# A change to a kernel

A Trainium2 kernel in raw Bass. Each change is traced through the code before it is run; then its result is given, and at the end why.

## The inputs

From the reference program:

~~~python
D_MODEL = 1024
BATCH = 1
SEQ = 256
DEPTH = 2
HEAD_DIM = 64
GROUP_HEADS = 4
GROUP_WIDTH = GROUP_HEADS * HEAD_DIM
N_GROUPS = 4
MIX_WIDTH = N_GROUPS * GROUP_WIDTH
ROPE_THETA = 10000.0
EPS = 1e-6
Q_BLOCK = 128
NEG = -1e30
MLA_Q_RANK = 192
MLA_KV_RANK = 128
MLA_NOPE = 64
MLA_ROPE = 32
MLA_V = 64
MLA_QK = MLA_NOPE + MLA_ROPE
SWA_KV_HEADS = 2
WINDOW = 128
MOBA_BLOCK = 256
MOBA_TOPK = 3
D_FF = 2816
CONV_WIDTH = 3
PLE_DIM = 256
SB_COLS = 3 * GROUP_WIDTH
MLA_COLS = MLA_Q_RANK + MLA_KV_RANK + MLA_ROPE
SWA_COLS = GROUP_WIDTH + 2 * SWA_KV_HEADS * HEAD_DIM
MOBA_COLS = 3 * GROUP_WIDTH
OFF_SB = 0
OFF_MLA = OFF_SB + SB_COLS
OFF_SWA = OFF_MLA + MLA_COLS
OFF_MOBA = OFF_SWA + SWA_COLS
N_IN = OFF_MOBA + MOBA_COLS
kernel_name = 'hybrid_parallel_head_groups_block'
_drawn_inputs = setup_inputs
def setup_inputs(seed: int = 0) -> dict:
    key = jax.random.key(seed)
    ks = jax.random.split(key, 32)
    f32 = jnp.float32
    def nrm(k, shape, fan_in):
        return jax.random.normal(k, shape, f32) * (fan_in ** -0.5)
    def gain(k, shape):
        return 1.0 + 0.05 * jax.random.normal(k, shape, f32)
    L = DEPTH
    return {
        'x': jax.random.normal(ks[0], (BATCH, SEQ, D_MODEL), f32),
        'p': jax.random.normal(ks[1], (DEPTH, BATCH, SEQ, PLE_DIM), f32),
        'positions': jnp.tile(jnp.arange(SEQ, dtype=jnp.int32)[None, :], (BATCH, 1)),
        'attn_norm': gain(ks[2], (L, D_MODEL)),
        'w_in': nrm(ks[3], (L, D_MODEL, N_IN), D_MODEL),
        'mla_q_norm': gain(ks[4], (L, MLA_Q_RANK)),
        'mla_w_uq': nrm(ks[5], (L, MLA_Q_RANK, GROUP_HEADS * MLA_QK), MLA_Q_RANK),
        'mla_kv_norm': gain(ks[6], (L, MLA_KV_RANK)),
        'mla_w_ukv': nrm(ks[7], (L, MLA_KV_RANK, GROUP_HEADS * (MLA_NOPE + MLA_V)), MLA_KV_RANK),
        'mla_q_gain': gain(ks[8], (L, MLA_QK)),
        'mla_k_gain': gain(ks[9], (L, MLA_QK)),
        'swa_q_gain': gain(ks[10], (L, HEAD_DIM)),
        'swa_k_gain': gain(ks[11], (L, HEAD_DIM)),
        'swa_sinks': 0.5 * jax.random.normal(ks[12], (L, GROUP_HEADS), f32),
        'moba_q_gain': gain(ks[13], (L, HEAD_DIM)),
        'moba_k_gain': gain(ks[14], (L, HEAD_DIM)),
        'group_norm': gain(ks[15], (L, MIX_WIDTH)),
        'w_o': nrm(ks[16], (L, MIX_WIDTH, D_MODEL), MIX_WIDTH * 2 * DEPTH),
        'ffn_norm': gain(ks[17], (L, D_MODEL)),
        'w_up': nrm(ks[18], (L, D_MODEL, 2 * D_FF), D_MODEL),
        'conv_w': nrm(ks[19], (L, CONV_WIDTH, 2 * D_FF), CONV_WIDTH),
        'conv_b': 0.01 * jax.random.normal(ks[20], (L, 2 * D_FF), f32),
        'w_down': nrm(ks[21], (L, D_FF, D_MODEL), D_FF * 2 * DEPTH),
        'ple_proj': nrm(ks[22], (L, PLE_DIM, D_MODEL), PLE_DIM * 2 * DEPTH),
        'ple_gate': nrm(ks[23], (L, D_MODEL, D_MODEL), D_MODEL),
    }
def setup_inputs(seed=0):
    import zlib
    import numpy as np
    out = dict(_drawn_inputs(seed))
    spreads = {}
    factors = {'mla_q_norm': 4.667,
     'mla_q_gain': 4.278,
     'mla_k_gain': 4.526,
     'swa_q_gain': 4.066,
     'swa_k_gain': 4.485,
     'swa_sinks': 64.0,
     'moba_q_gain': 4.8,
     'moba_k_gain': 4.567,
     'conv_b': 8.0}
    for name, (base, spread) in spreads.items():
        noise = np.random.default_rng([zlib.crc32(name.encode()), seed]).standard_normal(out[name].shape)
        drawn = base * np.exp(spread * noise) if base else spread * noise
        out[name] = __import__('jax').numpy.asarray(drawn.astype(out[name].dtype))
    for name, factor in factors.items():
        out[name] = (out[name] * factor).astype(out[name].dtype)
    return out
~~~

## The kernel

This version passes the check below. Parts that the changes do not touch are left out, as marked.

~~~python
from contextlib import ExitStack
import numpy as np
import concourse.bass as bass
from concourse import mybir
F32 = mybir.dt.float32
F32R = mybir.dt.float32r
BF16 = mybir.dt.bfloat16
I32 = mybir.dt.int32
ALU = mybir.AluOpType
ACT = mybir.ActivationFunctionType
AX = mybir.AxisListType
P = 128
D = 1024
SEQ = 256
DEPTH = 2
TT = SEQ // P
KT = D // P
H = 4
HD = 64
# ... lines 20 to 23 left out
QR, KVR = 192, 128
NOPE, PE_DIM = 64, 32
QK = NOPE + PE_DIM
# ... lines 27 to 32 left out
MLA_COLS = QR + KVR + PE_DIM
# ... lines 34 to 37 left out
S_MLAQ, S_MLAK = 256, 256 + QK
# ... lines 39 to 42 left out
S_ROW = -(-S_ALL // 16) * 16
RING = 3
DEEP = 6
(M_MLA_A, M_MLA_B, M_SB_Q, M_SB_K, M_SB_V, M_MOBA_A, M_MOBA_B, M_SWA_A, M_SWA_B, M_MOBA_V
 ) = range(10)
WIN_PARTS = [(OFF_MLA, MLA_COLS, 0, KT // 2), (OFF_MLA, MLA_COLS, KT // 2, KT // 2),
# ... lines 49 to 54 left out
GATE_ROWS = [(0, 2), (2, 2), (4, 2), (6, 1), (7, 1)]
U_WO = len(WIN_PARTS)
U_PROJ = U_WO + len(WO_ROWS)
# ... lines 58 to 63 stand in the diff
def eights(s):
    return s - sum(f < s for f in SEVEN)
def unit_up(s, half):
    return U_FFN + 2 * s + half
WHOLE = (M_MLA_A, M_MLA_B, U_PROJ)
# ... lines 69 to 79 left out
SLOT = 2048
# ... lines 81 to 128 left out
AT_START, AT_MIDDLE, AT_GATE = (4, 5, 6, 7), (0, 1, 2, 3), (4, 5, 6, 7)
# ... lines 130 to 135 left out
def build(nc, x_in, p_cols, positions, w_in, w_uq, w_ukv, attn_cols, norm_gains,
          small_gains, w_o, w_up, conv_cols, w_down, ple_proj, ple_gate, out):
    with ExitStack() as ctx:
        def sb(name, shape, dt=F32):
            return ctx.enter_context(nc.sbuf_tensor(name, shape, dt))
        def sem(name):
            return ctx.enter_context(nc.semaphore(name))
        with nc.sbuf_tensor("raw", [P, DEEP, SLOT], F32) as raw:
            pass
        wl = sb("wl", [P, DEEP, SLOT], F32R)
# ... lines 146 to 160 left out
        with nc.sbuf_tensor("proj_h", [P, SLOT], F32R) as proj_h:
            pass
        hT = sb("hT", [P, KT, SEQ])
        with nc.sbuf_tensor("quarters", [P, 2, 1536], F32) as quarters:
# ... lines 165 to 170 left out
        with nc.sbuf_tensor("g_plain", [P, 2 * STEPS, 512], F32) as g_plain:
# ... lines 172 to 174 left out
        with nc.sbuf_tensor("g_late", [P, 2, STEPS - EARLY, 2, SEQ], F32R) as g_late:
# ... lines 176 to 178 left out
        with nc.sbuf_tensor("mT_r", [P, 2 * H * SEQ], F32R) as mT_r:
# ... lines 180 to 186 left out
        tmp = sb("tmp", [P, 1024])
        with nc.sbuf_tensor("pT_l", [P, 2, SEQ], F32R) as pT_l:
# ... lines 189 to 191 left out
        with nc.sbuf_tensor("a_high", [P, 2, 7 * P], F32R) as a_high:
            pass
        ng = sb("ng", [P, 2 * D])
        with nc.sbuf_tensor("uq_l", [P, 2, H * QK], F32R) as uq_l:
            pass
        uq = sb("uq", [P, 2, H * QK])
        with nc.sbuf_tensor("ukv_l", [P, H * 2 * HD], F32R) as ukv_l:
# ... lines 199 to 204 left out
        pr = sb("pr", [P, 2, TT, 512])
        with nc.sbuf_tensor("pb_r", [P, 1536], F32R) as pb_r:
            pass
        pb = sb("pb", [P, 1536])
        with nc.sbuf_tensor("pt_r", [P, 1536], F32R) as pt_r:
# ... lines 210 to 218 left out
        sg = sb("sg", [P, S_ROW])
        conv = sb("conv", [P, 4, 2 * FT])
        pos_i = sb("pos_i", [P, TT], I32)
        pos_f = sb("pos_f", [P, TT])
        st = sb("st", [P, ST_ALL])
        ps = ctx.enter_context(nc.psum_tensor("ps", [P, 8, 512], F32))
# ... lines 225 to 231 left out
        cT_h, cT_l = (a[:, 0:768].rearrange("p (k n) -> p k n", k=3) for a in (pb_r, pt_r))
# ... lines 233 to 239 left out
        hT_h, hT_l = hT_all[:, :, 0, :], hT_all[:, :, 1, :]
# ... lines 241 to 250 left out
        def quarter_highs(i):
            return (proj_h, pt_r)[i % 2][:, 0:1536]
        both_sums, minus_both = (qk_swa[:, 2 * a:2 * a + 2, :].rearrange("p k n -> p (k n)")
                                 for a in range(2))
        def mixed(high, g):
            return (gT_h if high else gT_l)[:, 0] if g == GROUP_ORDER[0] else (
                hT_h if high else hT_l)[:, 2 * g:2 * g + 2, :]
# ... lines 258 to 260 left out
        tmp2 = tmp[:].rearrange("p (t n) -> p t n", t=TT)
        raw_landed = [sem(f"raw_landed{n}") for n in range(DEEP)]
        h_made = sem("h_made")
# ... lines 264 to 270 stand in the diff
        consts_made = sem("consts_made")
        signs_made = sem("signs_made")
        rope_step, rope_arg, rope_sin = sem("rope_step"), sem("rope_arg"), sem("rope_sin")
        rope_done = sem("rope_done")
        dve_step, pool_step = sem("dve_step"), sem("pool_step")
        F = {name: sem(name) for name in PER_LAYER}
        block = ctx.enter_context(nc.Block())
        def load_small(eng, layer):
            eng.dma_start(sg[:, 0:S_ALL], small_gains[layer].partition_broadcast(P)
                          ).then_inc(F["sg_landed"], 16)
            eng.dma_start(uq[:, 0, :], w_uq[layer][0:P, :]).then_inc(F["uq_landed"], 16)
            for rows in (slice(0, QR - P), slice(QR - P, P)):
                eng.dma_start(uq[rows, 1, :], w_uq[layer][P:QR, :]).then_inc(F["uq2_landed"], 16)
# ... lines 284 to 286 left out
        def quarter(i):
            t, half = divmod(i, 2)
            return t, slice(half * 512, (half + 1) * 512)
        def stat(a, n=1):
            return st[:, a:a + n]
        def per_head(ap, width):
            return ap.unsqueeze(2).broadcast_to([P, ap.shape[1], width])
        def unit_done(eng, layer, u):
            eng.wait_ge(w_used, layer * UNITS + u + 1 + RING)
# ... lines 296 to 300 left out
        def ffn_lows(layer, u):
            n = STEPS - DVE_FROM
# ... lines 303 to 311 stand in the diff
                    slot, k = u % DEEP, src.shape[1]
                    if layer or u >= DEEP:
                        sp.wait_ge(w_used, layer * UNITS + u - DEEP + 1 + RING)
                    sp.dma_start(raw[:, slot, 0:COLS[u]].rearrange("p (k n) -> p k n", k=k),
                                 src).then_inc(raw_landed[slot], 16)
                def rows(w, k, n):
                    return w[layer][k * P:(k + n) * P, :].rearrange("(k p) n -> p k n", p=P)
                def load_up(s, half):
                    w = w_up[layer].rearrange("(k p) n -> p k n", p=P)
# ... lines 321 to 329 stand in the diff
                    load(rows(w_o, k, m), U_WO + n)
                load(rows(ple_proj, 0, 2), U_PROJ)
                for s in range(STEPS):
                    for half in range(2):
                        load_up(s, half)
                    if s == 2 and layer + 1 < DEPTH:
                        load_small(sp, layer + 1)
                for s in range(STEPS):
                    load(rows(w_down, 2 * s, 2), U_DOWN + s)
                for n, (k, m) in enumerate(GATE_ROWS):
                    load(rows(ple_gate, k, m), U_GATE + n)
            for i in range(4):
                t, c = quarter(i)
                sp.wait_ge(F["x_done"], 4 * (DEPTH - 1) + i + 1)
                sp.dma_start(out[0, t * P:(t + 1) * P, c], x[:, t, c]).then_inc(out_landed, 16)
            sp.wait_ge(out_landed, 16 * 4)
        @block.gpsimd
        def _(pool):
# ... lines 348 to 364 left out
            def chained(ins):
                steps[0] += 1
                ins.then_inc(pool_step, 1)
                pool.wait_ge(pool_step, steps[0])
            def mean(a, n, width):
                return pool.tensor_scalar(stat(a, n), stat(a, n), 1.0 / width, EPS, ALU.mult,
# ... lines 371 to 373 left out
            for layer in range(DEPTH):
                base = before(layer)
                def low(u, done=ffn_l_made):
                    slot, n = u % DEEP, COLS[u]
                    pool.wait_ge(h_made, highs(layer, u))
                    pool.tensor_tensor(wl[:, slot, 0:n], raw[:, slot, 0:n],
                                       w_high(u)[:, 0:n].bitcast(F32), ALU.subtract
                                       ).then_inc(done, 1)
                def x_root(n, t):
# ... lines 383 to 389 stand in the diff
                    pool.tensor_tensor(stat(ST_X + 6 + t), stat(ST_X + 4 + t), neg_half[:, 0:1],
                                       ALU.pow).then_inc(F["roots"], 1)
                def group_root(n):
                    pool.wait_ge(F["group_sq"], base["group_sq"] + TT * (n + 1))
                    chained(mean(ST_G + 4 * n, TT, GW))
                    inverse_root(ST_G + 4 * n, TT).then_inc(F["roots"], 1)
                def query_scale(rs, r, width):
                    pool.tensor_scalar(stat(rs, 8).rearrange("p (t h) -> p t h", t=TT), r,
                                       width ** -0.5, 0.0, ALU.mult, ALU.add
                                       ).then_inc(F["roots"], 1)
                def heads_root(a, kh, rs, n, group=None):
                    m = TT * (H + kh)
                    pool.wait_ge(F["sums_ready"], base["sums_ready"] + n)
                    chained(mean(a, m, HD))
# ... lines 404 to 464 left out
        def _(act):
            act.dma_start(gcol[:], attn_cols).then_inc(gcol_landed, 16)
            def x_square(i):
                t, c = quarter(i)
                return act.activation(hn[:, t, c], x[:, t, c], ACT.Square, scale=D ** -0.5,
                                      accum_out=stat(ST_X + i))
            for layer in range(DEPTH):
                base = before(layer)
                def high(u, halves=None):
                    slot, n, c = u % DEEP, COLS[u], 0
                    act.wait_ge(raw_landed[slot],
                                (layer * (UNITS // DEEP) + u // DEEP + 1) * 16)
                    last = u - RING
                    while last in WHOLE:
                        last -= RING
                    act.wait_ge(w_used, layer * UNITS + last + 1 + RING)
                    if halves:
                        c = n // 2
                        act.activation(w_high(u)[:, 0:c], raw[:, slot, 0:c], ACT.Copy
                                       ).then_inc(F[halves], 1)
                    act.activation(w_high(u)[:, c:n], raw[:, slot, c:n], ACT.Copy
                                   ).then_inc(h_made, 1)
                def x_high(n, banks, quarters=range(4)):
                    for k in quarters:
# ... lines 489 to 495 stand in the diff
                            src = ps[:, banks[k], :].rearrange("p (k n) -> p k n", k=4)
                        act.activation((hU_h if n == 4 else hT_h)[:, c[0], c[1]], src, ACT.Copy
                                       ).then_inc(F["xT_high"], 1)
                def latent_high(a, unit, layer, name):
                    n = COLS[unit]
                    act.wait_ge(raw_landed[unit], (layer * (UNITS // DEEP) + 1) * 16)
                    act.activation(a[:, 0:n], raw[:, unit, 0:n], ACT.Copy).then_inc(F[name], 1)
                def copied(dst, src, ready, n, done, **kw):
                    if ready == "unit":
                        unit_done(act, layer, n)
                    else:
                        act.wait_ge(F[ready], base[ready] + n)
                    act.activation(dst, src, ACT.Copy, **kw).then_inc(F[done], 1)
                def rooted(dst, src, t, name, n, done):
# ... lines 510 to 513 left out
                    act.activation(dst, src, ACT.Identity, scale=stat(ST_X + 6 + t)
                                   ).then_inc(F[done], 1)
# ... lines 516 to 549 left out
                def group_mix(n):
                    g = GROUP_ORDER[n]
                    copied(mixed(True, g),
                           ps[:, 7, :].rearrange("p (k n) -> p k n", k=2),
                           "groups_T", n + 1, "mix_ready")
                if layer:
                    x_high(0, AT_START, (0, 1))
                    act.wait_ge(F["x_done"], 4 * layer)
# ... lines 558 to 572 stand in the diff
                    for o, t in ((neg_tri_r, neg_tri), (neg_ones_r, neg_ones)):
                        act.activation(o[:], t[:], ACT.Copy).then_inc(signs_made, 1)
                act.dma_start(pT[:], p_cols[layer]).then_inc(F["p_landed"], 16)
# ... lines 576 to 578 left out
                for t in range(TT):
                    rooted(pr[:, 0, t, 0:MLA_COLS], ps[:, t, 0:MLA_COLS], t, "unit", M_MLA_B,
                           "pr_ready")
                for t in range(TT):
                    act.wait_ge(F["pr_ready"], base["pr_ready"] + t + 1)
                    act.activation(rot[:, t, 0:MLA_COLS], pr[:, 0, t, 0:MLA_COLS], ACT.Square
                                   ).then_inc(F["squared"], 1)
                act.wait_ge(F["uq_landed"], base["uq_landed"] + 16)
                act.wait_ge(F["uq2_landed"], base["uq2_landed"] + 32)
# ... lines 588 to 603 stand in the diff
                for t in range(TT):
                    copied(mq[:, t].rearrange("p h n -> p (h n)"), ps[:, 4 + 2 * t, 0:H * QK],
                           "mla_up", 1 + t, "mla_up_ready")
                    copied(pr[:, 0, t, :], ps[:, 5 + 2 * t, :], "lat_T", 2, "mla_up_ready")
                act.wait_ge(F["mla_up_ready"], base["mla_up_ready"] + 4)
                act.wait_ge(F["sums_ready"], base["sums_ready"] + 1)
                act.activation(rot[:, :, 0:H * QK], mq.rearrange("p t h n -> p t (h n)"),
                               ACT.Square).then_inc(F["squared"], 1)
                for t in range(TT):
                    act.activation(
                        tmp[:, t * 256:(t + 1) * 256].rearrange("p (h n) -> p h n", h=H),
                        mkv[:, t, :, 0:NOPE], ACT.Square).then_inc(F["squared"], 1)
# ... lines 616 to 637 left out
                act.activation(rot[:], pr[:, 1], ACT.Square).then_inc(F["squared"], 1)
# ... lines 639 to 693 left out
                act.wait_ge(raw_landed[U_PROJ % DEEP],
# ... lines 695 to 711 left out
                for i in range(4):
                    act.wait_ge(F["x_mid"], base["x_mid"] + i + 1)
                    x_square(i).then_inc(F["x_squared"], 1)
# ... lines 715 to 774 left out
                for s in range(DVE_FROM, STEPS):
                    if s in SEVEN:
                        act.wait_ge(F["w_sums"], base["w_sums"] + 4 * SEVEN.index(s) + 2)
# ... lines 778 to 792 left out
                for b in range(4):
# ... lines 794 to 800 left out
                    if layer + 1 < DEPTH and b:
                        act.wait_ge(F["x_done"], base["x_done"] + b)
                        x_square(b - 1).then_inc(F["x_squared"], 1)
        @block.tensor
        def _(pe):
            pe.sem_inc(w_used, RING)
# ... lines 807 to 811 left out
            for layer in range(DEPTH):
                base = before(layer)
                def unit(u):
                    if u in WHOLE:
                        pe.wait_ge(raw_landed[u % DEEP],
# ... lines 817 to 832 left out
                def project_tile(u, t, banks, col, quarters=None, part=None):
                    (slot, high), (_, w, k0, n) = unit(u), WIN_PARTS[u]
                    if quarters is not None:
                        pe.wait_ge(F["hT_ready"], base["hT_ready"] + 2 * t + quarters + 1)
                    for i in part or range(n):
                        k, c, tok = k0 + i, slice(i * w, (i + 1) * w), slice(t * P, (t + 1) * P)
                        o = ps[:, banks[t], col:col + w]
                        if u in WHOLE:
                            mm = pe.matmul(o, hT[:, k, tok], raw[:, slot, c], start=k == 0,
                                           stop=k == KT - 1, skip_group_check=True)
                        else:
                            mm = split_product(o, hT_h[:, k, tok], hT_l[:, k, tok],
                                               high[:, c], wl[:, slot, c], k == 0,
                                               k == KT - 1)
                    if t == TT - 1 and i == n - 1:
                        mm.then_inc(w_used, 1)
# ... lines 849 to 851 left out
                def project_T(u, bank, columns=range(2), blocks=range(KT), halves=False):
                    slot, high = (u % DEEP, w_high(u)) if halves else unit(u)
                    for j in columns:
                        for k in blocks:
                            c = slice(k * 256 + j * P, k * 256 + (j + 1) * P)
                            mm = split_product(ps[:, bank, j * 256:(j + 1) * 256],
                                               high[:, c], wl[:, slot, c], hT_h[:, k, :],
                                               hT_l[:, k, :], j == 0 and k == 0, k == KT - 1)
                    if j == 1 and k == KT - 1:
                        mm.then_inc(w_used, 1)
                def x_T(src, banks, ready, quarters=range(4)):
                    for k in quarters:
                        t, half = divmod(k, 2)
                        if ready:
                            pe.wait_ge(F[ready[0]], base[ready[0]] + ready[1] + k + 1)
# ... lines 867 to 873 stand in the diff
                                              src[:, t, c:c + P], ident[:])
                        mm.then_inc(F["xT_ready"], 1)
                def wide(u, n, k0, act_h, act_l, first, last, name=None):
                    slot, high = unit(u)
                    for b in range(4):
                        t, half = divmod(b, 2)
                        tok = slice(t * P, (t + 1) * P)
                        for k in range(n):
                            c = slice(k * D + half * 512, k * D + half * 512 + 512)
                            mm = split_product(ps[:, b, :],
                                               act_h[:, k0 + k, tok], act_l[:, k0 + k, tok],
                                               high[:, c], wl[:, slot, c],
# ... lines 886 to 888 left out
                    mm.then_inc(w_used, 1)
# ... lines 890 to 975 left out
                def o_turned(n, bank, order=PAIRED):
                    pe.wait_ge(F["o_copied"], base["o_copied"] + n + 1)
                    for t in range(TT):
                        o = ps[:, bank, t * GW:(t + 1) * GW].rearrange(
                            "p (a b n) -> p a b n", a=2, b=2)
                        for j in range(2):
                            mm = pe.transpose(o[:, :, j, :] if order == PAIRED else o[:, j],
# ... lines 983 to 989 stand in the diff
                            mm = pe.matmul(o, act[:, KT // 2 + i, tok],
# ... lines 991 to 1008 stand in the diff
                    name = "xT_low" if lows else "xT_high"
                    pe.wait_ge(F[name], base[name] + 2 * t + 2)
                    for i in range(KT // 2):
                        k, c = KT // 2 + i, slice(i * MLA_COLS, (i + 1) * MLA_COLS)
                        o = ps[:, t, 0:MLA_COLS]
                        if lows:
                            mm = pe.matmul(o, hT_l[:, k, tok], pt_r[:, c], start=False,
                                           stop=k == KT - 1, skip_group_check=True)
                        else:
                            pe.matmul(o, hT_h[:, k, tok], pt_r[:, c], start=False, stop=False,
                                      skip_group_check=True)
                            pe.matmul(o, hT_h[:, k, tok], wl[:, M_MLA_B, c], start=False,
                                      stop=False, skip_group_check=True)
                    if lows and t == TT - 1:
                        mm.then_inc(w_used, 1)
                def latent_A(t, lows):
                    tok = slice(t * P, (t + 1) * P)
                    pe.wait_ge(F["mla_a_low"], layer)
                    name = "xT_low" if lows else "xT_high"
                    pe.wait_ge(F[name], base[name] + 2 * t + 1)
                    for k in range(KT // 2):
                        o, c = ps[:, t, 0:MLA_COLS], slice(k * MLA_COLS, (k + 1) * MLA_COLS)
                        if lows:
                            mm = pe.matmul(o, hT_l[:, k, tok], pb_r[:, c], start=False,
                                           stop=False, skip_group_check=True)
                        else:
                            pe.matmul(o, hT_h[:, k, tok], pb_r[:, c], start=k == 0, stop=False,
                                      skip_group_check=True)
                            pe.matmul(o, hT_h[:, k, tok], mT_r[:, c], start=False, stop=False,
                                      skip_group_check=True)
# ... lines 1039 to 1049 stand in the diff
                    latent_B(0, False)
                    x_T(x, AT_START, None, quarters=(3,))
                    latent_B(0, True)
# ... lines 1053 to 1056 left out
                pe.wait_ge(F["xT_low"], base["xT_low"] + 4)
                pe.wait_ge(F["sbq_low"], base["sbq_low"] + 1)
                project_T(M_SB_Q, 2, blocks=range(0, KT // 2), halves=True)
                project_T(M_SB_Q, 2, blocks=range(KT // 2, KT))
# ... lines 1061 to 1066 left out
                for t in range(TT):
# ... lines 1068 to 1071 left out
                    mm.then_inc(F["lat_T"], 1)
# ... lines 1073 to 1101 left out
                def sb_keys(i, tile):
                    h = PAIRED[i]
                    rows = slice((h % 2) * HD, (h % 2 + 1) * HD)
# ... lines 1105 to 1174 left out
                def project_out(n, banks=range(4), blocks=None):
# ... lines 1176 to 1189 left out
                    if b == 3 and k == m - 1:
                        mm.then_inc(w_used, 1)
# ... lines 1192 to 1274 left out
                def project_p(n, blocks=range(2)):
# ... lines 1276 to 1287 left out
                    else:
                        mm.then_inc(w_used, 1)
# ... lines 1290 to 1298 left out
                def up(s, half):
# ... lines 1300 to 1302 left out
                    for j in range(2):
# ... lines 1304 to 1310 left out
                        if s == 0 and half == 0 and j == 0:
                            pe.wait_ge(F["xT_low"], base["xT_low"] + 5)
                            for k, c in enumerate(cols):
                                if k % 4 == 0:
                                    pe.wait_ge(F["xT_high"], base["xT_high"] + 7 + k // 4)
# ... lines 1316 to 1319 left out
                            for k, c in enumerate(cols):
                                if k % 4 == 0:
                                    pe.wait_ge(F["xT_low"], base["xT_low"] + 7 + k // 4)
# ... lines 1323 to 1330 left out
                    mm.then_inc(w_used, 1)
# ... lines 1332 to 1335 left out
                def down_seven(i):
# ... lines 1337 to 1363 left out
                    product(1, a22, high, low, 2).then_inc(w_used, 1)
# ... lines 1365 to 1373 left out
                for t in range(TT):
                    tok = slice(t * P, (t + 1) * P)
                    pe.wait_ge(F["xT_high"], base["xT_high"] + 8 + 2 * t + 1)
# ... lines 1377 to 1384 left out
                    pe.wait_ge(F["xT_low"], base["xT_low"] + 8 + 2 * t + 2)
# ... lines 1386 to 1391 left out
                mm.then_inc(w_used, 1)
# ... lines 1393 to 1407 left out
                for half in range(2):
                    for n in range(2, len(GATE_ROWS)):
                        mm = gate(n, 1, half)
                        if half == 1:
                            mm.then_inc(w_used, 1)
# ... lines 1413 to 1417 left out
        def _(dve):
# ... lines 1419 to 1425 left out
            def chained(ins):
                steps[0] += 1
                ins.then_inc(dve_step, 1)
                dve.wait_ge(dve_step, steps[0])
            def rope_angles():
                dve.wait_ge(pos_landed, 16)
                rope_chained(dve.tensor_copy(pos_f[:], pos_i[:]))
                dve.wait_ge(consts_made, 7)
                angle, turns = tmp[:, 128:192], tmp[:, 192:256]
                for t in range(TT):
                    rope_chained(ts(angle[:, t * 32:(t + 1) * 32], inv_freq[:], pos_f[:, t:t + 1],
                                    None, ALU.mult))
                rope_chained(ts(turns, angle, float(1.0 / (2.0 * np.pi)), MAGIC, ALU.mult,
                                ALU.add))
                rope_chained(ts(turns, turns, -MAGIC, None, ALU.add))
            def rope_remainders():
# ... lines 1442 to 1447 left out
                rope_chained(tt(tmp[:, 64:128], tmp[:, 64:128], tmp[:, 0:64], ALU.min))
                ts(tmp[:, 64:128], tmp[:, 64:128], float(np.pi / 2), None, ALU.add
                   ).then_inc(rope_arg, 1)
            def rope_tables():
                dve.wait_ge(rope_sin, 2)
                dve.tensor_copy(rope_c[:, :, 32:64], rope_c[:, :, 0:32])
                chained(ts(rope_s[:, :, 0:32], rope_s[:, :, 32:64], -1.0, None, ALU.mult))
                for a in range(2):
                    dve.tensor_copy(rope_c32[:, :, a * 16:(a + 1) * 16], rope_c[:, :, 0:32:2])
                    last = dve.tensor_copy(rope_s32[:, :, a * 16:(a + 1) * 16],
                                           rope_s[:, :, a * 32:(a + 1) * 32:2])
                last.then_inc(rope_done, 1)
                dve.wait_ge(rope_done, 1)
# ... lines 1461 to 1467 stand in the diff
                   gcol[:, layer, c].unsqueeze(2).broadcast_to([P, 4, P]), ALU.mult
                   ).then_inc(F["hT_ready"], 1)
            for layer in range(DEPTH):
                base = before(layer)
                def x_mean(t):
                    dve.wait_ge(F["x_squared"], base["x_squared"] + 4 + 2 * t + 2)
                    stt(stat(ST_X + 4 + t), stat(ST_X + 2 * t), EPS, stat(ST_X + 2 * t + 1),
                        ALU.add, ALU.add).then_inc(F["mean_ready"], 1)
                def norm(n):
                    for i in range(4):
                        t, c = quarter(i)
# ... lines 1479 to 1482 left out
                        stt(hn[:, t, c], x[:, t, c], stat(ST_X + 6 + t), g, ALU.mult, ALU.mult
                            ).then_inc(F["hn_ready"], 1)
                def x_low(n, banks, quarters=range(4)):
# ... lines 1486 to 1492 stand in the diff
                        tt(l[o], src, h[o].bitcast(F32), ALU.subtract
                           ).then_inc(F["xT_low"], 1)
                def latent_low(o, a, unit, n, high, low):
                    dve.wait_ge(F[high], n)
                    c = slice(0, COLS[unit])
                    tt(o[:, c], raw[:, unit, c], a[:, c].bitcast(F32), ALU.subtract
                       ).then_inc(F[low], 1)
                def rotate(i, c, n):
# ... lines 1501 to 1503 left out
                    src, r, o = view(pr[:, 1]), view(rot), view(tmp2)
                    last = tt(r, src, gc[:, i].unsqueeze(2).broadcast_to([P, TT, n, HD]), ALU.mult)
# ... lines 1506 to 1533 left out
                def split_unit(u):
                    slot, n = u % DEEP, COLS[u]
                    dve.wait_ge(raw_landed[slot],
# ... lines 1537 to 1611 left out
                def divided(n, bank, den):
                    chained(dve.reciprocal(stat(RDEN, 8), stat(den, 8)))
                    dve.wait_ge(F["o_T"], base["o_T"] + n + 1)
                    tt(out_heads(n), ps[:, bank, :].rearrange("p (t h n) -> p t h n", t=TT, h=H),
                       stat(RDEN, 8).rearrange("p (t h) -> p t h", t=TT).unsqueeze(3)
                       .broadcast_to([P, TT, H, HD]), ALU.mult).then_inc(F["group_out"], 1)
                def group_norm(n):
                    dve.wait_ge(F["roots"], base["roots"] + (10 + n if n else 9))
                    c = GROUP_ORDER[n] * GW
                    for t in range(TT):
                        o, g = hn[:, t, c:c + GW], ng[:, G_GROUP + c:G_GROUP + c + GW]
                        src = o if n else ps[:, 3, t * GW:(t + 1) * GW]
                        last = stt(o, src, stat(ST_G + 4 * n + 2 + t), g, ALU.mult, ALU.mult)
# ... lines 1625 to 1645 stand in the diff
                        last = ts(tmp[:, 768 + t * P:768 + (t + 1) * P], neg_ones[:],
                                  stat(ST_X + 6 + t), -1.0, ALU.mult, ALU.mult)
# ... lines 1648 to 1653 stand in the diff
                for a, c, w in ((ST_L, 0, QR), (ST_L + 2, QR, KVR), (ST_PE, QR + KVR, PE_DIM)):
                    last = dve.tensor_reduce(stat(a, 2), rot[:, :, c:c + w], AX.X, ALU.add)
                sums_made(last, 1)
# ... lines 1657 to 1659 left out
                def rope32(o, src, scratch, shape):
                    full, half = [*shape, PE_DIM], [*shape, 16]
                    def table(a, c, w):
                        a = a[:, :, c:c + w]
                        return a if len(shape) == 2 else a.unsqueeze(2).broadcast_to([*shape, w])
                    one, two = scratch
                    tt(one, src, table(rope_c32, 0, PE_DIM), ALU.mult)
                    at = [slice(None)] * (len(shape))
                    for a in range(2):
                        last = tt(two[(*at, slice(a * 16, a * 16 + 16))],
                                  src[(*at, slice(16 - a * 16, 32 - a * 16))],
# ... lines 1671 to 1681 stand in the diff
                    key_rotation()
                dve.wait_ge(F["roots"], base["roots"] + 3)
                for t in range(TT):
                    for j, (c, w, g) in enumerate(((0, P, S_QN), (QR, KVR, S_KVN))):
                        v = pr[:, 0, t, c:c + w]
                        stt(v, v, stat(ST_L + 4 + 2 * j + t), sg[:, g:g + w], ALU.mult, ALU.mult)
                    o = pr[:, 0, t, LAT_TWICE:LAT_TWICE + P].rearrange("p (a n) -> p a n", a=2)
                    v, g = (a.unsqueeze(1).broadcast_to([P, 2, QR - P]) for a in (
# ... lines 1690 to 1698 stand in the diff
                for o, w, h in ((uq_l, uq, uq_h), (ukv_l, ukv, ukv_h)):
                    tt(o[:], w[:], h[:].bitcast(F32), ALU.subtract).then_inc(F["up_low"], 1)
                for t in range(TT):
                    dve.wait_ge(F["cT_ready"], base["cT_ready"] + t + 1)
                    tok = slice(t * P, (t + 1) * P)
                    src = ps[:, 4 + t, 0:384].rearrange("p (k n) -> p k n", k=3)
                    tt(cT_l[:, 0:3:2, tok], src[:, 0:3:2], cT_h[:, 0:3:2, tok].bitcast(F32),
                       ALU.subtract)
                    o = cT_h[QR - P:P, 1, tok]
                    tt(o, src[QR - P:P, 1], o.bitcast(F32), ALU.subtract).then_inc(F["cT_low"], 1)
                def sb_rooted(rows, heads, bank, scale):
                    c = ps[rows, bank, :].rearrange("p (k n) -> p k n", k=2)
                    stt(qk_sb[rows, heads, :], c, scale,
                        rrow[rows].unsqueeze(1).broadcast_to([rows.stop - rows.start, 2, SEQ]),
                        ALU.mult, ALU.mult).then_inc(F["sbT_ready"], 1)
# ... lines 1714 to 1716 left out
                dve.wait_ge(F["rrow_ready"], base["rrow_ready"] + 1)
                unit_done(dve, layer, M_SB_Q)
                for rows, heads in EVEN_ODD:
# ... lines 1720 to 1725 stand in the diff
                                  rot[:, :, 0:H * QK].rearrange("p t (h n) -> p t h n", n=QK),
                                  AX.X, ALU.add)
                sums_made(dve.tensor_reduce(
                    stat(ST_M + 8, 8), tmp[:, 0:512].rearrange("p (h n) -> p h n", n=NOPE),
                    AX.X, ALU.add), 2)
                q8 = mq.rearrange("p t h n -> p (t h) n")
                chained(tt(q8, q8, sg[:, S_MLAQ:S_MLAQ + QK].unsqueeze(1)
                           .broadcast_to([P, 8, QK]), ALU.mult))
                qpe = mq[:, :, :, NOPE:QK]
                rope32(qpe, qpe, [tmp[:, 512 + 256 * a:768 + 256 * a].rearrange(
# ... lines 1736 to 1804 left out
                def add_to_x(name, unit, done, quarters=range(4)):
                    for b in quarters:
# ... lines 1807 to 1811 left out
                        tt(x[:, t, c], x[:, t, c], ps[:, b, :], ALU.add).then_inc(F[done], 1)
# ... lines 1813 to 1828 left out
                def taps(s, half):
                    par, bank = s % 2, 4 * (1 - s % 2) + 2 * half
                    for tap, name, before in ((1, "tap1", "tap2"), (0, "conv_done", "tap1")):
                        d = 2 - tap
                        for j in range(2):
# ... lines 1834 to 1837 left out
                            stt(o, ps[:, bank + j, 0:SEQ - d], conv[:, tap, f:f + 1], o,
                                ALU.mult, ALU.add).then_inc(F[name], 1)
                def product(s):
# ... lines 1841 to 1844 left out
                    tt(o, g, cv[s % 2][:, 2:4, :], ALU.mult).then_inc(F["prod"], 1)
# ... lines 1846 to 1859 left out
                def weight_sums(i):
                    u = U_DOWN + SEVEN[i]
                    slot = u % DEEP
                    dve.wait_ge(raw_landed[slot],
# ... lines 1864 to 1965 left out
~~~

## The check

Each version is built for the chip and then run in the instruction-level simulator with its race detector on. The run must end, and the outputs must be finite and agree with the reference within bounds. A version can fail by a data race, a semaphore race, a deadlock, NaN or inf, wrong values, a read of memory that it has not written, or a refusal by the build. The simulator fills memory that was never written with NaN and refuses most reads of bytes that still belong to an earlier tile. The race detector takes semaphore waits and drains, with what follows from them, as order. Queue order serves between TensorE's matmuls and transposes, except in the row-tile case below; on another engine it does not order a compute instruction's write after an earlier compute instruction's read, whatever the distance. It also counts as data races, when nothing orders them, two engines on one PSUM bank and 32-partition quadrant, reads included; two matmuls from different row tiles of one tiling mode into one bank and quadrant; and two Pool instructions in which different Q7 cores both read or both write the same 16 partitions, the cores being counted from each operand's start partition. A wait on an engine's compute instruction covers its earlier compute instructions. Most reads of SBUF or PSUM bytes last written under another tensor's name are refused, padding included.

## Change 1, to the kernel above

~~~diff
--- before.py
+++ after.py
@@ -58,6 +58,9 @@
 U_FFN = U_PROJ + 1
 U_POOL = U_FFN + 2
 STEPS = FT // 2
+FIRST = (0, 2, 1, 3)
+def turn(layer, n, k):
+    return FIRST.index(k) if layer == 0 and n == 0 else k
 SEVEN = (4, 6, 8)
 FEW = len(SEVEN)
 DVE_FROM = 3
@@ -264,7 +267,8 @@
         l_made = sem("l_made")
         ffn_l_made = sem("ffn_l_made")
         w_used = sem("w_used")
-        x_landed = [sem(f"x_landed{t}") for t in range(TT)]
+        x_landed = [sem(f"x_landed{k}") for k in range(4)]
+        first_rows = sem("first_rows")
         pos_landed = sem("pos_landed")
         gcol_landed = sem("gcol_landed")
         out_landed = sem("out_landed")
@@ -303,9 +307,11 @@
             return layer * (UNITS - U_POOL - n) + (u + 1 - U_POOL - (n if u >= U_GATE else 0))
         @block.sync
         def _(sp):
-            def load_x(t):
-                sp.dma_start(x[:, t, :], x_in[0, t * P:(t + 1) * P, :]).then_inc(x_landed[t], 16)
-            load_x(0)
+            def load_x(k):
+                t, c = quarter(k)
+                sp.dma_start(x[:, t, c], x_in[0, t * P:(t + 1) * P, c]).then_inc(x_landed[k], 16)
+            for k in FIRST[0:2]:
+                load_x(k)
             for layer in range(DEPTH):
                 base = before(layer)
                 def load(src, u):
@@ -321,9 +327,15 @@
                     c = s * 256 + half * DFF
                     load(w[:, :, c:c + 256], unit_up(s, half))
                 for u, (c, w, k, n) in enumerate(WIN_PARTS):
+                    if layer == 0 and u == M_MLA_A:
+                        sp.dma_start(raw[:, u, 0:2 * w].rearrange("p (k n) -> p k n", k=2),
+                                     rows(w_in, 0, 2)[:, :, c:c + w]).then_inc(first_rows, 16)
+                        sp.dma_start(raw[:, u, 2 * w:4 * w].rearrange("p (k n) -> p k n", k=2),
+                                     rows(w_in, 2, 2)[:, :, c:c + w]).then_inc(raw_landed[u], 16)
+                        for q in FIRST[2:4]:
+                            load_x(q)
+                        continue
                     load(rows(w_in, k, n)[:, :, c:c + w], u)
-                    if layer == 0 and u == M_MLA_A:
-                        load_x(1)
                     if layer == 0 and u == M_SB_K:
                         load_small(sp, 0)
                 for n, (k, m) in enumerate(WO_ROWS):
@@ -383,7 +395,8 @@
                     if n:
                         pool.wait_ge(F["mean_ready"], base["mean_ready"] + t + 1)
                     else:
-                        pool.wait_ge(F["x_squared"], base["x_squared"] + 2 * t + 2)
+                        pool.wait_ge(F["x_squared"],
+                                     base["x_squared"] + turn(layer, n, 2 * t + 1) + 1)
                         chained(pool.tensor_tensor(stat(ST_X + 4 + t), stat(ST_X + 2 * t),
                                                    stat(ST_X + 2 * t + 1), ALU.add))
                         chained(mean(ST_X + 4 + t, 1, 1))
@@ -489,7 +502,7 @@
                         t, half = divmod(k, 2)
                         c = slice(4 * half, 4 * half + 4), slice(t * P, (t + 1) * P)
                         if n == 0:
-                            act.wait_ge(F["hT_ready"], base["hT_ready"] + k + 1)
+                            act.wait_ge(F["hT_ready"], base["hT_ready"] + turn(layer, 0, k) + 1)
                             src = hT[:, c[0], c[1]]
                         else:
                             act.wait_ge(F["xT_ready"], base["xT_ready"] + n + k + 1)
@@ -558,15 +571,16 @@
                     x_square(3).then_inc(F["x_squared"], 1)
                     x_high(0, AT_START, (2, 3))
                 else:
-                    for t in range(TT):
-                        act.wait_ge(x_landed[t], 16)
-                        for half in range(2):
-                            x_square(2 * t + half).then_inc(F["x_squared"], 1)
-                        if t == 0:
-                            act.dma_start(pos_i[:], positions).then_inc(pos_landed, 16)
-                            x_high(0, AT_START, (0, 1))
+                    for k in FIRST[0:2]:
+                        act.wait_ge(x_landed[k], 16)
+                        x_square(k).then_inc(F["x_squared"], 1)
+                    act.dma_start(pos_i[:], positions).then_inc(pos_landed, 16)
+                    x_high(0, AT_START, FIRST[0:2])
+                    for k in FIRST[2:4]:
+                        act.wait_ge(x_landed[k], 16)
+                        x_square(k).then_inc(F["x_squared"], 1)
                     latent_high(pt_r, M_MLA_B, 0, "mla_high")
-                    x_high(0, AT_START, (2, 3))
+                    x_high(0, AT_START, FIRST[2:4])
                 high(M_SB_Q, halves="sbq_high")
                 if layer == 0:
                     act.wait_ge(consts_made, 12)
@@ -588,16 +602,16 @@
                 act.wait_ge(F["ukv_landed"], base["ukv_landed"] + 16)
                 for o, w in ((uq_h, uq), (ukv_h, ukv)):
                     act.activation(o[:], w[:], ACT.Copy).then_inc(F["up_high"], 1)
+                high(4)
+                for t in range(TT):
+                    copied(cT_h[:, :, t * P:(t + 1) * P],
+                           ps[:, 4 + t, 0:384].rearrange("p (k n) -> p k n", k=3),
+                           "lat_T", 1 + t, "cT_ready")
                 if layer == 0:
                     act.wait_ge(rope_arg, 1)
                     for table, a in ((rope_s[:, :, 32:64], 0), (rope_c[:, :, 0:32], 64)):
                         act.activation(table, tmp[:, a:a + 64].rearrange("p (t n) -> p t n", t=TT),
                                        ACT.Sin).then_inc(rope_sin, 1)
-                high(4)
-                for t in range(TT):
-                    copied(cT_h[:, :, t * P:(t + 1) * P],
-                           ps[:, 4 + t, 0:384].rearrange("p (k n) -> p k n", k=3),
-                           "lat_T", 1 + t, "cT_ready")
                 high(5)
                 act.dma_start(ng[:], norm_gains[layer, D:3 * D].partition_broadcast(P)
                               ).then_inc(F["ng_landed"], 16)
@@ -867,7 +881,7 @@
                         elif layer:
                             pe.wait_ge(F["x_done"], 4 * (layer - 1) + k + 1)
                         else:
-                            pe.wait_ge(x_landed[t], 16)
+                            pe.wait_ge(x_landed[k], 16)
                         for j in range(4):
                             c = (4 * half + j) * P
                             mm = pe.transpose(ps[:, banks[k], j * P:(j + 1) * P],
@@ -983,7 +997,14 @@
                                               oT[:, j * 256 + t * P:j * 256 + (t + 1) * P],
                                               ident[:])
                     mm.then_inc(F["o_T"], 1)
-                def latent_B_highs_first(t):
+                def latent_A_plain(t, blocks):
+                    pe.wait_ge(F["hT_ready"], base["hT_ready"] + turn(0, 0, 2 * t) + 1)
+                    for k in blocks:
+                        mm = pe.matmul(ps[:, t, 0:MLA_COLS], hT[:, k, t * P:(t + 1) * P],
+                                       raw[:, M_MLA_A, k * MLA_COLS:(k + 1) * MLA_COLS],
+                                       start=k == 0, stop=False, skip_group_check=True)
+                    return mm
+                def latent_B_by_pass(t):
                     tok, o = slice(t * P, (t + 1) * P), ps[:, t, 0:MLA_COLS]
                     def blocks(act, w, stop=False):
                         for i in range(KT // 2):
@@ -991,18 +1012,16 @@
                                            w[:, i * MLA_COLS:(i + 1) * MLA_COLS], start=False,
                                            stop=stop and i == KT // 2 - 1, skip_group_check=True)
                         return mm
+                    done = turn(0, 0, 2 * t + 1) + 1
                     pe.wait_ge(F["mla_high"], base["mla_high"] + 1)
-                    pe.wait_ge(F["xT_high"], base["xT_high"] + 2 * t + 2)
+                    pe.wait_ge(F["xT_high"], base["xT_high"] + done)
                     blocks(hT_h, pt_r)
-                    if t == 0:
-                        pe.wait_ge(F["xT_low"], base["xT_low"] + 2)
-                        blocks(hT_l, pt_r)
-                        pe.wait_ge(F["mla_low"], base["mla_low"] + 1)
-                        blocks(hT_h, wl[:, M_MLA_B], stop=True)
-                    else:
-                        blocks(hT_h, wl[:, M_MLA_B])
-                        pe.wait_ge(F["xT_low"], base["xT_low"] + 4)
-                        blocks(hT_l, pt_r, stop=True).then_inc(w_used, 1)
+                    pe.wait_ge(F["mla_low"], base["mla_low"] + 1)
+                    blocks(hT_h, wl[:, M_MLA_B])
+                    pe.wait_ge(F["xT_low"], base["xT_low"] + done)
+                    mm = blocks(hT_l, pt_r, stop=True)
+                    if t == TT - 1:
+                        mm.then_inc(w_used, 1)
                 def latent_B(t, lows):
                     tok = slice(t * P, (t + 1) * P)
                     pe.wait_ge(F["mla_low"], base["mla_low"] + 1)
@@ -1039,11 +1058,15 @@
                     if lows:
                         mm.then_inc(w_used, 1)
                 if layer == 0:
+                    x_T(x, AT_START, None, quarters=FIRST[0:2])
+                    pe.wait_ge(first_rows, 16)
+                    latent_A_plain(0, range(0, 2))
+                    pe.wait_ge(raw_landed[M_MLA_A], 16)
+                    latent_A_plain(0, range(2, 4))
+                    x_T(x, AT_START, None, quarters=FIRST[2:4])
+                    latent_A_plain(1, range(4)).then_inc(w_used, 1)
                     for t in range(TT):
-                        x_T(x, AT_START, None, quarters=(2 * t, 2 * t + 1))
-                        project_tile(M_MLA_A, t, (0, 1), 0, quarters=0)
-                    for t in range(TT):
-                        latent_B_highs_first(t)
+                        latent_B_by_pass(t)
                 else:
                     x_T(x, AT_START, None, quarters=(2,))
                     project_tile(M_MLA_A, 0, (0, 1), 0, quarters=0)
@@ -1461,7 +1484,7 @@
             def turned(layer, k):
                 base = before(layer)
                 t, half = divmod(k, 2)
-                dve.wait_ge(F["xT_ready"], base["xT_ready"] + k + 1)
+                dve.wait_ge(F["xT_ready"], base["xT_ready"] + turn(layer, 0, k) + 1)
                 c = slice(4 * half, 4 * half + 4)
                 tt(hT[:, c, t * P:(t + 1) * P],
                    ps[:, AT_START[k], :].rearrange("p (k n) -> p k n", k=4),
@@ -1486,7 +1509,7 @@
                     for k in quarters:
                         t, half = divmod(k, 2)
                         o = (slice(None), slice(4 * half, 4 * half + 4), slice(t * P, (t + 1) * P))
-                        dve.wait_ge(F["xT_high"], base["xT_high"] + n + k + 1)
+                        dve.wait_ge(F["xT_high"], base["xT_high"] + n + turn(layer, n, k) + 1)
                         src = hT[o] if n == 0 else ps[:, banks[k], :].rearrange(
                             "p (k n) -> p k n", k=4)
                         h, l = (hU_h, hU_l) if n == 4 else (hT_h, hT_l)
@@ -1625,21 +1648,19 @@
                     last.then_inc(F["group_done"], 1)
                 if layer == 0:
                     dve.wait_ge(gcol_landed, 16)
-                    for k in range(2):
+                    for k in FIRST[0:2]:
                         turned(layer, k)
-                    x_low(0, AT_START, (0, 1))
-                    for k in range(2, 4):
+                    x_low(0, AT_START, FIRST[0:2])
+                    for k in FIRST[2:4]:
                         turned(layer, k)
                     latent_low(wl[:, M_MLA_B], pt_r, M_MLA_B, 1, "mla_high", "mla_low")
-                    x_low(0, AT_START, (2, 3))
+                    x_low(0, AT_START, FIRST[2:4])
                 else:
                     x_low(0, AT_START, (0, 1))
                     for k in range(2, 4):
                         turned(layer, k)
                         x_low(0, AT_START, (k,))
                 low(M_SB_Q, halves=True)
-                if layer == 0:
-                    rope_angles()
                 def roots_wide():
                     dve.wait_ge(F["roots"], base["roots"] + 2)
                     for t in range(TT):
@@ -1648,6 +1669,8 @@
                     last.then_inc(F["roots_wide"], 1)
                 if layer:
                     roots_wide()
+                else:
+                    rope_angles()
                 low(3)
                 dve.wait_ge(F["sg_landed"], base["sg_landed"] + 16)
                 dve.wait_ge(F["squared"], base["squared"] + 2)
@@ -1671,11 +1694,11 @@
                                   table(rope_s32, a * 16, 16), ALU.mult)
                     chained(last)
                     return tt(o, one, two, ALU.add)
+                kp = tmp[:, 512:576].rearrange("p (t n) -> p t n", t=TT)
+                chained(tt(kp, pr[:, 0, :, QR + KVR:MLA_COLS],
+                           sg[:, S_MLAK + NOPE:S_MLAK + QK].unsqueeze(1)
+                           .broadcast_to([P, TT, PE_DIM]), ALU.mult))
                 def key_rotation():
-                    kp = tmp[:, 512:576].rearrange("p (t n) -> p t n", t=TT)
-                    chained(tt(kp, pr[:, 0, :, QR + KVR:MLA_COLS],
-                               sg[:, S_MLAK + NOPE:S_MLAK + QK].unsqueeze(1)
-                               .broadcast_to([P, TT, PE_DIM]), ALU.mult))
                     chained(rope32(kpe[:], kp, [tmp[:, 576 + 64 * a:640 + 64 * a].rearrange(
                         "p (t n) -> p t n", t=TT) for a in range(2)], [P, TT]))
                 if layer:
@@ -1690,9 +1713,6 @@
                         pr[:, 0, t, P:QR], sg[:, S_QN + P:S_QN + QR]))
                     last = stt(o, v, stat(ST_L + 4 + t), g, ALU.mult, ALU.mult)
                     last.then_inc(F["lat_done"], 1)
-                if layer == 0:
-                    rope_tables()
-                    key_rotation()
                 dve.wait_ge(F["row_root"], base["row_root"] + 1)
                 dve.tensor_copy(rrow[:], ps[:, 7, 256:512]).then_inc(F["rrow_ready"], 1)
                 dve.wait_ge(F["up_high"], base["up_high"] + 2)
@@ -1720,6 +1740,9 @@
                     sb_rooted(rows, heads, 2, HD ** -0.5)
                 unit_done(dve, layer, M_SB_K)
                 sb_rooted(slice(0, P), slice(H, H + 2), 3, 1.0)
+                if layer == 0:
+                    rope_tables()
+                    key_rotation()
                 low(5)
                 dve.wait_ge(F["squared"], base["squared"] + 5)
                 dve.tensor_reduce(stat(ST_M, 8),
~~~

### Trace

1. The hunks, in order.
- `FIRST = (0, 2, 1, 3)` and `turn` are added. `turn` is a permutation only for layer 0 with n == 0.
- `x_landed` goes from 2 to 4 semaphores, and `first_rows` is new.
- SP loads x by quarters. Unit M_MLA_A of layer 0 is loaded in two DMAs into `raw` slot 0.
- Pool's `x_root` and ACT's `x_high` change wait values. ACT's layer-0 prologue is reordered.
- ACT's two Sin activations move behind `high(4)` and the `cT_h` copies.
- PE's `x_T` waits on `x_landed[k]`. `latent_A_plain` and `latent_B_by_pass` write banks 0 and 1.
- DVE's `turned` and `x_low` change wait values, and their order in layer 0 changes.
- DVE's `kp` product (`tmp[:, 512:576]`) moves ahead of the roots wait. `rope_tables` and `key_rotation` move behind the `sb_rooted` calls.

2. Does the split load cover the unit? M_MLA_A is unit 0 with w = 352, k = 0, n = 4. The first DMA takes row blocks 0 and 1 into columns 0:704. The second takes blocks 2 and 3 into 704:1408. Source and destination are both [128, 2, 352]. `continue` skips the normal load, and the `M_SB_K` test it also skips is false at u = 0. The x quarters are [128, 512] on both sides.

3. Do the semaphore totals hold? For this load `raw_landed[0]` gets 16 from the second DMA only, so unit 0 of layer 0 still contributes one 16. `first_rows` gets 16 once and is waited once.
The next DMA into slot 0 is unit 6, which waits `w_used` >= 6 - 6 + 1 + 3 = 4. That is RING plus the increment on `latent_A_plain(1, range(4))`. PE had waited for both `first_rows` and `raw_landed[M_MLA_A]` before that increment, so both halves have landed and been read.

4. `turn(0, 0, k)` by hand: 0→0, 2→1, 1→2, 3→3.
PE transposes quarters 0, 2, 1, 3 into banks 4, 6, 5, 7. `xT_ready` therefore reaches 1, 2, 3, 4 for those quarters. `turned` waits 1 for quarter 0, 2 for quarter 2, 3 for quarter 1 and 4 for quarter 3. DVE calls it in that order, so `hT_ready` follows the same numbering.
ACT's `x_high` waits `turn + 1` on `hT_ready` and raises `xT_high` in the order 0, 2, 1, 3. DVE's `x_low` waits the matching `xT_high` values and raises `xT_low` likewise. In layer 1 and for n = 4 or 8, `turn` returns k, as before.

5. Does Pool read a square before it exists? ACT squares 0, 2, then 1, 3. For t = 0 Pool waits `turn(0, 0, 1) + 1` = 3, by which time quarters 0, 2 and 1 are done. For t = 1 it waits 4. The operands `ST_X + 2t` and `ST_X + 2t + 1` are both written.

6. `latent_A_plain`. For t = 0 it waits `hT_ready` 1, which is quarter 0, `hT[:, 0:4, 0:128]`. Blocks 0 and 1 run after `first_rows`, blocks 2 and 3 after `raw_landed`. For t = 1 it waits 2, which is quarter 2, `hT[:, 0:4, 128:256]`. All reads are covered.
`start` is set at k == 0 only, once per bank. Per the Trainium skill's PSUM page, the first-matmul flag clears bits in its own bank, so the transposes into banks 5 and 7 between the groups leave bank 0's partial sum alone. Both operands are F32.

7. `latent_B_by_pass`. `done` is 3 for t = 0 and 4 for t = 1. The third `xT_high` and the third `xT_low` are quarter 1, which holds blocks 4 to 7 of token tile 0. The fourth are quarter 3.
The three products hh, h·wl and l·h are all present, once each per t. `wl[:, M_MLA_B]` is waited through `mla_low`, `pt_r` through `mla_high`. `stop` falls on the last block. `w_used` rises once, at t = 1, to 5, and ACT's `rooted` through unit M_MLA_B needs 1 + 1 + 3 = 5. PE completes matmuls in order, so bank 0 is finished too.

8. Is there a cycle in the prologue? SP issues x0, x2, both halves of unit 0, x1 and x3 with no wait.
PE's `latent_A_plain(0)` needs `turned(0)`, which needs only the first transpose and `gcol`. DVE's `x_low` of 0 and 2 needs ACT's `x_high` of 0 and 2, which needs `hT_ready` 1 and 2, already raised. DVE's `turned(1)` needs the third transpose, and PE reaches it after the weights. ACT's `latent_high` waits on no DVE result, so `mla_high` arrives for `latent_low`. ACT's `x_high` of 1 and 3 needs `hT_ready` 3 and 4, raised before `latent_low`. The chain ends.

9. Can the moved Sin deadlock? ACT now waits `lat_T` before Sin. `lat_T` needs DVE's `lat_done`, and `rope_tables` no longer stands before DVE's `cT_ready` wait. Had it stayed there, DVE would wait `rope_sin` while ACT waited only on `lat_T`; that is not a cycle either.
The new DVE order reaches `rope_tables` after `unit_done(dve, layer, M_SB_K)`. ACT's Sin needs `rope_arg`, from `rope_remainders`, whose call site is left out; the changed waits in front of its likely place near the sums are the prologue's, which step 8 found met. `high(4)` steps over WHOLE unit 1 to -2 and waits `w_used` 2, already met. A left-out Pool wait on `rope_done` cannot be judged.

10. Sin reads `tmp[:, 0:128]`, and ACT later writes squares into `tmp[:, 0:512]`. The old route from Sin ran through `rope_sin`, DVE and `cT_low`, and it is now gone. Is a write after a read left to ACT's queue order?
ACT executes `act.wait_ge(F["mla_up_ready"], base["mla_up_ready"] + 4)`. Those four increments come from ACT copies issued after both Sins, and a wait on an engine's compute instruction covers its earlier compute instructions. The order survives the loss.

11. `kp` reads `pr[:, 0, :, 320:352]`. ACT later overwrites the whole of `pr[:, 0, t, :]`, which is why the read had to come before the `cT_low` work. ACT's copy follows its wait on `mla_up`, and PE's up-projection consumes the `cT_low` results, issued on DVE after the chained `kp`. PE's wait for them is among left-out lines.
`pr` is ready, because `squared` >= 2 is waited above and follows `pr_ready`. `sg` is waited too. `sg` is reloaded only at s == 2 of the FFN loads.

12. Does `kp` survive until layer 0's `key_rotation`? The visible writers of `tmp` in between are ACT's squares (0:512). `key_rotation`'s scratch is 576:704. The query rope's scratch from 512 starts afterwards on DVE, behind chained instructions. The bytes 512:576 are kept.
`rope_tables` waits `rope_sin` 2 before reading ACT's tables, then waits `rope_done` before `rope32` uses them. `kpe` is complete before `sums_made(..., 2)`; its consumers are left out.

13. PSUM banks around the reorder: ACT's `cT_h` copies read banks 4 and 5, and DVE reads each only after `cT_ready`. The Sins touch SBUF only. In the prologue, DVE reads banks 4, 6, 5 and 7, each only after its `xT_ready` value, and PE's latent products write banks 0 and 1.

14. Weighing. Every permuted wait matches its producer's order, the weight split is covered, and the block counts are right. The riskiest new access is ACT's square into `tmp[:, 0:512]` after its own Sin read, closed by the wait on `mla_up_ready` + 4. Next is `kp` held in `tmp[:, 512:576]`, with no visible overwriter. What remains is left-out code that might lean on the earlier `rope_done` or `kpe`. The forecast is a pass.

Verdict before the run: it passes the check (chance of passing: 85 in 100).

### Result

The version passed the check. It also gave the right result on a Trainium2 chip.

## Why change 1 passed

A near version failed with a data race:

~~~text
RaceCondition: Single-core race (core 0)
READ(pr) without proper synchronization with prior op WRITE(pr) which is Activation instruction #33, but this READ is only synchronized with Activation instructions through #29.
Prior Instruction I-676 : ACT Activation wait:S[lat_T]>=2 out=[dt.float32@pr_set:[[2048, 128], [1, 512]]] in=[dt.float32@ps_set+2560:[[4096, 128], [1, 512]], 0, 1, 0] func=ActivationFunctionType.Copy  update:S[mla_up_ready]++1
[cut]
~~~

From that version to this one:

~~~diff
--- before.py
+++ after.py
@@ -1695,9 +1695,9 @@
                     chained(last)
                     return tt(o, one, two, ALU.add)
+                kp = tmp[:, 512:576].rearrange("p (t n) -> p t n", t=TT)
+                chained(tt(kp, pr[:, 0, :, QR + KVR:MLA_COLS],
+                           sg[:, S_MLAK + NOPE:S_MLAK + QK].unsqueeze(1)
+                           .broadcast_to([P, TT, PE_DIM]), ALU.mult))
                 def key_rotation():
-                    kp = tmp[:, 512:576].rearrange("p (t n) -> p t n", t=TT)
-                    chained(tt(kp, pr[:, 0, :, QR + KVR:MLA_COLS],
-                               sg[:, S_MLAK + NOPE:S_MLAK + QK].unsqueeze(1)
-                               .broadcast_to([P, TT, PE_DIM]), ALU.mult))
                     chained(rope32(kpe[:], kp, [tmp[:, 576 + 64 * a:640 + 64 * a].rearrange(
                         "p (t n) -> p t n", t=TT) for a in range(2)], [P, TT]))
~~~

The place most easily broken is the DVE read of `pr[:, 0, :, QR + KVR:MLA_COLS]`. ACT later overwrites all 512 columns with `copied(pr[:, 0, t, :], ps[:, 5 + 2 * t, :], "lat_T", 2, "mla_up_ready")`. The change moves layer 0's `key_rotation()` from just after `lat_done` to behind the `sb_rooted` calls, where that ACT copy may already have run.

The line that keeps it right is the `kp` product, hoisted out of `key_rotation` and `chained`. It now completes before DVE raises `lat_done`. ACT's copy waits `lat_T` 2, and PE raises `lat_T` in the turn that uses those latents; PE's own wait is in left-out lines, so that link is likely. The late `key_rotation` then no longer reads `pr`; it reads `kp` in `tmp[:, 512:576]`, its own scratch and the rope tables.

The near version kept the product inside `key_rotation`. Its message names a READ of `pr` against Activation #33, with `wait:S[lat_T]>=2` and input `ps_set+2560`. That is 5 * 512, bank 5, so t = 0, and `lat_T` 2 fits layer 0. The read was synchronized only through #29. The deciding rule comes from the check: only waits and drains, with what follows from them, count as order across engines. In the kernel before the change, calling `key_rotation()` before the `cT_low` work protected the read.

The trace in hindsight. The forecast was right. Step 11 decided it: it found the `pr` overwrite and put the `kp` read ahead of it. It went by `mla_up` and `cT_low`, which is sound but longer than the copy's own `lat_T` wait, and it rested on PE waits in left-out lines. Step 14 ranked the `tmp` square and the holding of `kp` highest, while the near version broke at the `pr` read. The simulator pass settles the doubts of steps 9 and 12 about left-out uses of `rope_done` and `kpe` for the simulator; the chip run separately gave the right result.

To carry over. When a block is moved later on one engine, list every buffer it reads and check whether another engine's overwrite was held back only by the block's old place; a read hoisted out must stand before the increment that releases that overwrite.
